# A change to a kernel

A Trainium2 kernel in Tile. Each change is traced through the code before it is run; then its result is given, and at the end why.

## The inputs

From the reference program:

~~~python
D_MODEL = 1024
BATCH = 1
SEQ = 256
DEPTH = 1
HEAD_DIM = 64
N_HEADS_TOTAL = D_MODEL // HEAD_DIM
N_HEADS_MOBA = N_HEADS_TOTAL // 2
N_HEADS_SWA = N_HEADS_TOTAL - N_HEADS_MOBA
N_KV_SWA = 2
GQA_GROUP = N_HEADS_SWA // N_KV_SWA
MIX_WIDTH = N_HEADS_TOTAL * HEAD_DIM
MOBA_BLOCK = 256
MOBA_TOPK = 3
MOBA_QCHUNK = 16
SWA_WINDOW = 128
N_BUCKETS = 32
MAX_DISTANCE = 128
D_FF = 4 * D_MODEL
EPS = 1e-6
W_A = N_HEADS_MOBA * HEAD_DIM
W_QB = N_HEADS_SWA * HEAD_DIM
W_KVB = N_KV_SWA * HEAD_DIM
D_IN = 3 * W_A + W_QB + 2 * W_KVB
MIX_WIDTH_2 = 256
CONV_K = 3
GMLP_GROUPS = 4
GMLP_CHUNK = 128
SB_HEADS = MIX_WIDTH_2 // HEAD_DIM
FOX_HEADS = MIX_WIDTH_2 // HEAD_DIM
Q_BLOCK = 128
N_BRANCH = 4
FFN_HIDDEN = -(-8 * D_MODEL // (3 * 256)) * 256
IN_SPLIT_SIZES = (MIX_WIDTH_2, MIX_WIDTH_2, MIX_WIDTH_2, 2 * MIX_WIDTH_2, MIX_WIDTH_2, MIX_WIDTH_2, MIX_WIDTH_2,
                  MIX_WIDTH_2, MIX_WIDTH_2, MIX_WIDTH_2, FOX_HEADS, N_BRANCH * D_MODEL)
def setup_inputs(seed=0):
    out = dict(first_inputs(seed))
    for name, value in second_inputs(seed + 1).items():
        if name != "x":
            out[name + "_2"] = value
    return out
def setup_inputs(seed=0):
    import zlib
    import numpy as np
    out = dict(_drawn_inputs(seed))
    spreads = {}
    factors = {'sinks': 6.327,
     'b1': 5.465,
     'b2': 8.0,
     'gmlp_ln_g_2': 6.344,
     'gmlp_ln_b_2': 26.21,
     'fox_q_norm_g_2': 8.0,
     'fox_k_norm_g_2': 8.0,
     'b_spatial_2': 3.483,
     'norm_ffn_g_2': 3.115}
    for name, (base, spread) in spreads.items():
        noise = np.random.default_rng([zlib.crc32(name.encode()), seed]).standard_normal(out[name].shape)
        drawn = base * np.exp(spread * noise) if base else spread * noise
        out[name] = __import__('jax').numpy.asarray(drawn.astype(out[name].dtype))
    for name, factor in factors.items():
        out[name] = (out[name] * factor).astype(out[name].dtype)
    return out
~~~

## The kernel

This version passes the check below. Parts that the changes do not touch are left out, as marked.

~~~python
from contextlib import ExitStack
import concourse.bass as bass
import concourse.tile as tile
from concourse import mybir
from concourse._compat import with_exitstack
F32 = mybir.dt.float32
F32R = mybir.dt.float32r
AF = mybir.ActivationFunctionType
ALU = mybir.AluOpType
AX = mybir.AxisListType
PSUM = bass.MemoryType.PSUM
DRAM = bass.MemoryType.DRAM
EPS = 1e-6
D = 1024
S = 256
BIG = 1e30
FMAX = 3.0e38
C_BADA = 0
C_G0 = 48
C_G2 = 56
C_B1 = 64
C_CONV = 96
C_FQ = 102
C_FK = 103
NCOL = 104
R_G1 = 0
R_G3 = 1024
R_LNG = 2048
R_LNB = 2304
R_SINK = 2560
R_BF = 2568
# ... lines 32 to 34 left out
R_GM = 5644
R_GF = 6668
R_C = 7692
NROW = 8716
# ... lines 39 to 43 left out
):
# ... lines 45 to 47 left out
    def free(ap):
        n = 1
        for z in ap.shape[1:]:
            n *= z
        return n
    def key_of(ap):
        return getattr(ap, "tensor", ap).name, getattr(ap, "offset", 0) // 1024
    class Paced:
        def __init__(self, engine, name, fixed, each, delay):
            self.engine, self.name, self.fixed, self.each, self.delay = engine, name, fixed, each, delay
        def __getattr__(self, op):
            f = getattr(self.engine, op)
            def call(*args, **kw):
                aps = [(k, z) for k, z in list(enumerate(args)) + list(kw.items()) if hasattr(z, "shape")]
                outs = [z for k, z in aps if k in ("out", "accum_out") or k == 0]
                n = free(outs[0])
                if self.name == "T":
                    lhs = kw["lhsT"] if "lhsT" in kw else args[1]
                    cost = n * self.each * (1 if lhs.dtype == F32R else 4)
                else:
                    cost = self.fixed + self.each * n
                if op == "dma_start":
                    cost = 4.0
                    now["dma"] = max(now["dma"], now["T"], now["V"]) + n * outs[0].shape[0] * 4 / 350e3
                begin = now[self.name]
                for _, z in aps:
                    by, t = written.get(key_of(z), ("", 0.0))
                    if by != self.name:
                        begin = max(begin, t)
                end = begin + cost
                now[self.name] = begin + 1.1 if op == "dma_start" else end
                if op == "tensor_tensor_reduce":
                    outs.append(aps[-1][1])
                for z in outs:
                    written[key_of(z)] = self.name, end + self.delay
                return f(*args, **kw)
            return call
    P = nc.sync
    G = Paced(nc.gpsimd, "G", 0.4, 2 / 960, 0.1)
    V = Paced(nc.vector, "V", 0.06, 1 / 960, 0.13)
    A = Paced(nc.scalar, "A", 0.2, 1 / 1400, 0.13)
    T = Paced(nc.tensor, "T", 0.0, 1 / 2400, 0.15)
    NRAW, NW, NADA, NADA0, SLACK = 3, 4, 2, 5, 1.0
    ALLP = slice(None)
    const = ctx.enter_context(tc.tile_pool(name="const", bufs=1))
    rawp = ctx.enter_context(tc.tile_pool(name="rawp", bufs=NRAW))
    wp = ctx.enter_context(tc.tile_pool(name="wp", bufs=NW))
    xp = ctx.enter_context(tc.tile_pool(name="xp", bufs=1))
    hp = ctx.enter_context(tc.tile_pool(name="hp", bufs=2))
    rowp = ctx.enter_context(tc.tile_pool(name="rowp", bufs=2))
    npool = ctx.enter_context(tc.tile_pool(name="npool", bufs=3))
    fullp = ctx.enter_context(tc.tile_pool(name="fullp", bufs=2))
    adap = ctx.enter_context(tc.tile_pool(name="adap", bufs=NADA))
    sm = ctx.enter_context(tc.tile_pool(name="sm", bufs=16))
    mmp = ctx.enter_context(tc.tile_pool(name="mmp", bufs=2, space=PSUM))
    bp = ctx.enter_context(tc.tile_pool(name="bp", bufs=4, space=PSUM))
    dram = ctx.enter_context(tc.tile_pool(name="dram", bufs=1, space=DRAM))
    ctx.enter_context(tc.manual_schedule())
    def small(name, n):
        return sm.tile([128, n], F32, name=name, tag="sm")
    def n4(name, n=1024):
        return npool.tile([128, n], F32, name=name, tag="n4")
    def row4(name):
        return rowp.tile([128, D], F32, name=name, tag="row4")
    def mm_tile():
        return mmp.tile([128, 1024], F32, name="mm", tag="mm")
    def b_tile():
        return bp.tile([128, 512], F32, name="b", tag="b")
    def sub(pair, *ix):
        return tuple(z[ix] for z in pair)
    def flat(pair):
        return tuple(z.rearrange("p k n -> p (k n)") for z in pair)
    specs = []
    at = {}
    def plan(key, nk, nn, pieces, kind="w"):
        at[key] = len(specs)
        specs.append((key, nk, nn, pieces, kind))
    def plan_cols(key, w, pieces, nn):
        for g in range(2):
            plan(key + (g,), 4, nn, [(off, n, w[g * 512:(g + 1) * 512, c0:c0 + n]) for off, n, c0 in pieces])
    def plan_rows(key, w, g, kind="w"):
        plan(key + (g,), 2, D, [(0, D, w[g * 256:(g + 1) * 256, :])], kind)
    units = []
    unit_at = {}
    def plan_ada(vec, fts, at=None):
        for ft in fts:
            unit_at[vec, ft] = len(units)
            units.append((vec, ft, len(specs) if at is None else at))
    for kp in range(4):
        for vec in (1, 0):
            plan_ada(vec, (2 * kp, 2 * kp + 1))
        plan(("qk", kp), 2, D, [(0, D, w_in[kp * 256:(kp + 1) * 256, 0:D])], "parts")
        plan(("vk", kp), 2, 768, [(off, n, w_in[kp * 256:(kp + 1) * 256, c0:c0 + n])
                                  for off, n, c0 in ((0, 512, 1024), (512, 256, 2048))])
    NSTART = len(specs)
    for g in range(2):
        plan(("qb", g), 4, 512, [(0, 512, w_in[g * 512:(g + 1) * 512, 1536:2048])], "swap")
    for g in range(4):
        plan_rows(("wo",), w_out, g, "raw")
    for k, at_ in enumerate((3,3,4,5,6,6,99,99)):
        plan_ada((2, 4, 3, 5)[k // 2], range(k % 2 * 4, k % 2 * 4 + 4), NSTART + at_)
    for i in range(8):
        plan_cols(("w1", i), w1, [(0, 512, i * 512)], 512)
        if i:
            for g in range(2):
                plan_rows(("w2",), w2, (i - 1) * 2 + g)
    for g in range(2):
        plan_rows(("w2",), w2, 14 + g)
    plan_cols(("f1",), w_in_2, [(0, 512, 2048)], 512)
    plan_cols(("f2",), w_in_2, [(0, 260, 2560)], 260)
    plan_cols(("sqk",), w_in_2, [(0, 512, 1280)], 512)
    plan_cols(("cbc",), w_in_2, [(0, 512, 0)], 512)
    plan_cols(("cxu",), w_in_2, [(0, 512, 512)], 512)
    plan_cols(("svv",), w_in_2, [(0, 256, 1792), (256, 256, 1024)], 512)
    for b in range(4):
        for i in range(2):
            plan_cols(("gate", b, i), w_in_2, [(0, 512, 2820 + b * D + i * 512)], 512)
            if i == (0 if b == 3 else 1):
                plan_rows(("wb",), w_branch, b)
    for g in range(4):
        plan_rows(("wo2",), w_out_2, g)
    NH = 2816
    NB = 11
    for i in range(NB):
        plan_cols(("wg", i), w_ffn_in, [(0, 256, i * 256), (256, 256, NH + i * 256)], 512)
        if i:
            plan_rows(("wf",), w_ffn_out, i - 1)
    plan_rows(("wf",), w_ffn_out, NB - 1)
    raws, split, adas = {}, {}, {}
    state = {"dma": 0, "next": 0, "half": 0, "live": 0, "raws": 0, "ada_dma": 0, "ada_next": 0, "freed": 0.0}
    arrives, spare = {}, []
    def arrival(nbytes):
        now["dma"] = max(now["dma"], now["T"], now["V"]) + nbytes / 350e3
        return now["dma"] + 2.2
    def fetch_w():
        i = state["dma"]
        if i >= len(specs):
            return False
        key, nk, nn, pieces, kind = specs[i]
        if kind == "raw":
            odd = key[-1] % 2
            if state["next"] < i or (not odd and state["live"] >= NW):
                return False
            state["live"] += 1 - odd
            state["next"] = i + 1
            raw = wp.tile([128, 2048], F32, name="wfull", tag=("whi", "wlo")[odd])
        elif state["raws"] >= NRAW:
            return False
        else:
            state["raws"] += 1
            raw = rawp.tile([128, 2048], F32, name="raw", tag="raw")[:, :nk * nn]
        r3 = raw.rearrange("p (k n) -> p k n", k=nk)
        if kind == "parts":
            for k in range(nk):
                P.dma_start(r3[:, k, :], pieces[0][2][k * 128:k * 128 + 128, :])
            pieces = []
        for off, n, src in pieces:
            P.dma_start(r3[:, :, off:off + n], src.rearrange("(k p) n -> p k n", p=128))
        arrives[i] = arrival(512 * nk * nn)
        if kind == "raw":
            split[i] = r3
            written[key_of(raw)] = "dma", arrives[i]
        else:
            raws[i] = raw
            written[key_of(raw)] = "dma", arrives[i]
        state["dma"] += 1
        return True
    def fetch_ada():
        i = state["ada_dma"]
        if i >= len(units):
            return False
        vec, ft, _ = units[i]
        if i < 16:
            if i - state["ada_next"] >= NADA0:
                return False
            raw = raw0.tile([128, D], F32, name="ada")
        else:
            if i - max(16, state["ada_next"]) >= (2 * NADA if i < 40 else NADA):
                return False
            if i < 40 and i % 4 >= NADA:
                if i == 18:
                    spare.append(hp.tile([128, 2048], F32, name="spare", tag="hlo"))
                raw = spare[0][:, i % 2 * D:i % 2 * D + D]
            else:
                raw = adap.tile([128, D], F32, name="ada")
        c0 = vec * D + ft * 128
        P.dma_start(raw, w_ada[c0:c0 + 128, :])
        adas[i] = raw, arrival(512 * D)
        written[key_of(raw)] = "dma", adas[i][1]
        state["ada_dma"] += 1
        return True
    def fetch():
        while True:
            i, j = state["ada_dma"], state["dma"]
            if i < 16 or j < NSTART:
                if not (fetch_ada() if i < len(units) and units[i][2] <= j else fetch_w()):
                    return
            else:
                ada_first = i < len(units) and units[i][2] <= j
                if not (fetch_ada() if ada_first else fetch_w() or units[i:] and units[i][2] > NSTART + 50 and fetch_ada()):
                    return
    def split_half():
        i, h = state["next"], state["half"]
        key, nk, nn, pieces, kind = specs[i]
        raw = raws[i]
        if h == 0:
            state["live"] += 1
            split[i] = tuple(wp.tile([128, 2048], F32R, name=n, tag=n)[:, :nk * nn] for n in ("whi", "wlo"))
        hi, lo = split[i]
        n = nk * nn // 2
        if kind == "swap":
            r3 = raw.rearrange("p (k n) -> p k n", k=nk)
            for k in range(nk // 2 * h, nk // 2 * h + nk // 2):
                ri = r3[:, k, :].rearrange("p (e j d) -> p j e d", e=2, d=64)
                h4 = hi[:, k * nn:(k + 1) * nn].rearrange("p (j e d) -> p j e d", e=2, d=64)
                l4 = lo[:, k * nn:(k + 1) * nn].rearrange("p (j e d) -> p j e d", e=2, d=64)
                A.copy(h4, ri)
                V.tensor_sub(l4, ri, h4.bitcast(F32))
        else:
            sl = slice(h * n, h * n + n)
            A.copy(hi[:, sl], raw[:, sl])
            V.tensor_sub(lo[:, sl], raw[:, sl], hi[:, sl].bitcast(F32))
        state["half"] = 1 - h
        if h:
            del raws[i]
            state["raws"] -= 1
            state["next"] += 1
            split[i] = (hi.rearrange("p (k n) -> p k n", k=nk), lo.rearrange("p (k n) -> p k n", k=nk))
            fetch()
    def ada_unit():
        i = state["ada_next"]
        vec, ft, _ = units[i]
        raw, _ = adas.pop(i)
        V.tensor_tensor_reduce(raw, raw, cbc, 1.0, colt[:, C_BADA + vec * 8 + ft:C_BADA + vec * 8 + ft + 1], ALU.mult,
                               ALU.add, mod[:, vec * 8 + ft:vec * 8 + ft + 1])
        state["ada_next"] += 1
        fetch()
    def modulation(vec, ft):
        while state["ada_next"] <= unit_at[vec, ft]:
            ada_unit()
    def bg():
        while state["paced"] and max(now["V"], now["A"]) < now["T"] + SLACK:
            i, j = state["next"], state["ada_next"]
            ada = j in adas and adas[j][1] <= now["T"]
            spl = i in raws and (state["half"] or (
                arrives[i] <= now["T"]
                and (state["live"] < NW - 1 or state["live"] < NW and state["freed"] + 1.0 <= now["T"])))
            if spl and not (ada and state["half"] == 0 and state["turn"]):
                split_half()
                state["turn"] = True
            elif ada:
                ada_unit()
                state["turn"] = False
            else:
                return
    state["turn"] = state["paced"] = False
    def W(*key):
        i = at[key]
        fetch()
        while state["next"] <= i:
            if state["dma"] <= state["next"]:
                ada_unit()
            else:
                split_half()
        return split[i]
    def done(*key):
        i = at[key]
        del split[i]
        if specs[i][4] != "raw" or key[-1] % 2:
            state["live"] -= 1
            state["freed"] = now["T"]
            fetch()
    def mm3(o, l, r, start, stop):
        lh, ll = l
        rh, rl = r
        T.matmul(out=o, lhsT=lh, rhs=rh, start=start, stop=False, skip_group_check=True)
        T.matmul(out=o, lhsT=lh, rhs=rl, start=False, stop=False, skip_group_check=True)
        T.matmul(out=o, lhsT=ll, rhs=rh, start=False, stop=stop, skip_group_check=True)
        bg()
    def prodB(o, w, c0, h, kts, nkt, first):
        for i, kt in enumerate(kts):
            mm3(o, sub(w, ALLP, i, slice(c0, c0 + 128)), sub(h, ALLP, kt, ALLP),
                start=(first and kt == 0), stop=(kt == nkt - 1))
    def prodA(o, w, c0, n, h, t, kts, nkt):
        for i, kt in enumerate(kts):
            mm3(o, sub(h, ALLP, kt, slice(t * 128, t * 128 + 128)), sub(w, ALLP, i, slice(c0, c0 + n)),
                start=(kt == 0), stop=(kt == nkt - 1))
    def quantaB(box, key, h, banks):
        def q(g, j):
            if g == 0 and j == 0:
                box["o"] = banks()
            if j == 0:
                box["w"] = W(*key, g)
            prodB(box["o"][j], box["w"], j * 128, h, range(g * 4, g * 4 + 4), 8, j % 2 == 0)
            if j == 3:
                done(*key, g)
        return [lambda g=g, j=j: q(g, j) for g in range(2) for j in range(4)]
    def mm_banks(box):
        def f():
            box["ps"] = mm_tile()
            return [box["ps"][:, j * 256:(j + 1) * 256] for j in range(4)]
        return f
    def weave(main, side):
        n, m = len(main), len(side)
        k = 0
        for i, q in enumerate(main):
            while k < m and k * n <= i * m:
                side[k]()
                k += 1
                bg()
            q()
            bg()
        while k < m:
            side[k]()
            k += 1
            bg()
    ph1a = ExitStack()
    biasp = ph1a.enter_context(tc.tile_pool(name="biasp", bufs=1))
    bias = [biasp.tile([128, 8, 256], F32, name=f"bias{i}") for i in range(2)]
    ph0 = ExitStack()
    raw0 = ph0.enter_context(tc.tile_pool(name="raw0", bufs=NADA0))
    xt = [xp.tile([128, D], F32, name=f"x{t}") for t in range(2)]
    colt = const.tile([128, NCOL], F32, name="colt")
# ... lines 371 to 376 left out
    mhalf = const.tile([128, 16], F32, name="mhalf")
    G.memset(mhalf, -0.5)
    ident = const.tile([128, 128], F32, name="ident")
# ... lines 380 to 382 left out
    ones = const.tile([128, 128], F32, name="ones")
    G.memset(ones, 1.0)
    def rstd(ss, n, count, name, more=None):
        v = small(name + "v", n)
        V.tensor_scalar(v, ss, 1.0 / count, EPS if more is None else more, op0=ALU.mult, op1=ALU.add)
        r = small(name + "r", n)
        G.tensor_tensor(r, v, mhalf[:, :n], op=ALU.pow)
        return r
    fetch()
    mod = const.tile([128, 48], F32, name="mod")
# ... lines 393 to 399 left out
    A1 = const.tile([128, 8], F32, name="A1")
    A2 = const.tile([128, 8], F32, name="A2")
    B1, B2 = mod[:, 0:8], mod[:, 24:32]
    def scales(vec, f0, n, dst, gain):
        modulation(vec, f0 + n - 1)
        V.scalar_tensor_tensor(dst[:, f0:f0 + n], mod[:, vec * 8 + f0:vec * 8 + f0 + n], 1.0,
                               colt[:, gain + f0:gain + f0 + n], op0=ALU.add, op1=ALU.mult)
    diag = {}
    def gates_diag(vec, half):
        modulation(vec, half * 4 + 3)
        dg = diag[half] = n4("dg", 512)
        for j in range(4):
            c = vec * 8 + half * 4 + j
            V.tensor_scalar(dg[:, j * 128:j * 128 + 128], ident, mod[:, c:c + 1], None, op0=ALU.mult)
    def gates_row(half, g):
        b = b_tile()
        T.matmul(out=b, lhsT=ones, rhs=diag.pop(half), start=True, stop=True)
        sl = slice(half * 512, half * 512 + 512)
        V.tensor_mul(g[:, sl], b, g[:, sl])
    def normed_T(xd, t, b4):
        xs, dg = xd
        for ft in range(8):
            c0 = (ft % 2) * 256 + t * 128
            T.matmul(out=b4[ft // 2][:, c0:c0 + 128], lhsT=xs[:, ft * 128:(ft + 1) * 128], rhs=dg, start=True, stop=True,
                     skip_group_check=True)
    def split_t(h, t, b4, a=None, b=None):
        ts = slice(t * 128, t * 128 + 128)
        for i in range(4):
# ... lines 428 to 433 left out
            full = fullp.tile([128, 256], F32, name="full")
            srcs = [b4[i][:, f * 256 + t * 128:f * 256 + t * 128 + 128] for f in range(2)]
            for f in range(2):
                ft = 2 * i + f
                A.activation(out=h[0][:, ft, ts], in_=srcs[f], func=AF.Identity, scale=a[:, ft:ft + 1],
                             bias=b[:, ft:ft + 1])
            for f in range(2):
                ft = 2 * i + f
                V.tensor_scalar(full[:, f * 128:f * 128 + 128], srcs[f], a[:, ft:ft + 1], b[:, ft:ft + 1], op0=ALU.mult,
                                op1=ALU.add)
            hi, lo = sub(h, ALLP, slice(2 * i, 2 * i + 2), ts)
            V.tensor_sub(lo, full.rearrange("p (f n) -> p f n", f=2), hi.bitcast(F32))
    def h_pair():
        return tuple(hp.tile([128, 2048], F32R, name=n, tag=n).rearrange("p (k n) -> p k n", n=256)
                     for n in ("hhi", "hlo"))
    def resid(t, y, gain):
        if gain is None:
            for i in range(2):
                sl = slice(i * 512, i * 512 + 512)
                V.tensor_add(xt[t][:, sl], y[:, sl], xt[t][:, sl])
            return
        tmp = n4("tmp")
        ss = small("ssy", 1)
        A.activation(out=tmp, in_=y, func=AF.Square, accum_out=ss)
        r = rstd(ss, 1, D, "ry")
        for i in range(2):
            sl = slice(i * 512, i * 512 + 512)
            V.tensor_mul(tmp[:, sl], y[:, sl], gain[:, sl])
        for i in range(2):
            sl = slice(i * 512, i * 512 + 512)
            V.scalar_tensor_tensor(xt[t][:, sl], tmp[:, sl], r, xt[t][:, sl], op0=ALU.mult, op1=ALU.add)
    def normed(t, grow):
        xn = n4("xn")
        ss = small("ssx", 2)
        for i in range(2):
            sl = slice(i * 512, i * 512 + 512)
            A.activation(out=xn[:, sl], in_=xt[t][:, sl], func=AF.Square, accum_out=ss[:, i:i + 1])
        def times_gain(i):
            if grow is not None:
                sl = slice(i * 512, i * 512 + 512)
                V.tensor_mul(xn[:, sl], xt[t][:, sl], grow[:, sl])
        s1 = small("ssum", 1)
        V.tensor_scalar(s1, ss[:, 0:1], 1.0 / D, EPS, op0=ALU.mult, op1=ALU.add)
        times_gain(0)
        r = rstd(ss[:, 1:2], 1, D, "rx", s1)
        times_gain(1)
        dg = fullp.tile([128, 256], F32, name="dg", tag="full")[:, :128]
        V.tensor_scalar(dg, ident, r, None, op0=ALU.mult)
        return (xt[t] if grow is None else xn), dg
    xTt = hp.tile([128, 2048], F32, name="xT", tag="hhi")
    xT = [xTt[:, 0:1024], xTt[:, 1024:2048]]
    pst = [[b_tile(), b_tile(), b_tile(), b_tile()]]
    for t in range(2):
        normed_T(normed(t, None), t, pst[0])
    for i in range(2):
        for j in range(2):
            A.copy(xT[i][:, j * 512:(j + 1) * 512], pst[0][i * 2 + j])
    rowc = const.tile([128, 524], F32, name="rowc")
    nsink = const.tile([128, 8], F32, name="nsink")
    sinkc = rowc[:, 512:520]
    dline = dram.tile([16, 32, 384], F32, name="dline")
    bl = b_tile()
    def bias_lines():
        T.matmul(out=bl[0:16, 0:384], lhsT=lin[:, 768:784], rhs=lin[:, 0:384], start=True, stop=False)
        T.matmul(out=bl[0:16, 0:384], lhsT=ident[0:32, 0:16], rhs=lin[:, 384:768], start=False, stop=True)
    def bias_copies():
        A.copy(lin[0:16, 0:384], bl[0:16, 0:384])
        G.dma_start(dline, lin[0:16, 0:384].unsqueeze(1).to_broadcast([16, 32, 384]))
    def bias_tiles(h0):
        for a in range(4):
            src = bass.AP(tensor=dline.tensor, offset=dline.offset + h0 * 32 * 384 + 127 - 32 * a,
                          ap=[[383, 32], [32 * 384, 8], [1, 256]])
            P.dma_start(bias[h0 // 8][32 * a:32 * a + 32], src)
        written[key_of(bias[h0 // 8])] = "dma", arrival(1 << 20)
    def small_rows():
        G.dma_start(G1, rows[:, R_G1:R_G1 + D].to_broadcast([128, D]))
        G.dma_start(rowc, rows[:, R_LNG:R_LNG + 524].to_broadcast([128, 524]))
    h1 = h_pair()
    psq, psk = mm_tile(), mm_tile()
    psva = [b_tile(), b_tile()]
    pskv = b_tile()
    ph1 = ExitStack()
    for kp in range(4):
        scales(1, kp * 2, 2, A1, C_G0)
        modulation(0, kp * 2 + 1)
        if kp == 2:
            bias_copies()
        fulls = []
        for ft in (kp * 2, kp * 2 + 1):
            src = xT[ft // 4][:, (ft % 4) * 256:(ft % 4 + 1) * 256]
            fulls.append(fullp.tile([128, 256], F32, name="full"))
            A.activation(out=h1[0][:, ft, :], in_=src, func=AF.Identity, scale=A1[:, ft:ft + 1], bias=B1[:, ft:ft + 1])
            V.tensor_scalar(fulls[-1], src, A1[:, ft:ft + 1], B1[:, ft:ft + 1], op0=ALU.mult, op1=ALU.add)
        for ft in (kp * 2, kp * 2 + 1):
            V.tensor_sub(h1[1][:, ft, :], fulls[ft % 2], h1[0][:, ft, :].bitcast(F32))
        if kp == 3:
            bias_tiles(0)
        w = W("qk", kp)
        wv = W("vk", kp)
        if kp == 0:
            bias_lines()
        if kp == 3:
            ph0.close()
            p1 = ph1.enter_context(tc.tile_pool(name="p1", bufs=1))
            u4 = ph1.enter_context(tc.tile_pool(name="u4", bufs=3))
            ap_ = ph1.enter_context(tc.tile_pool(name="ap", bufs=3))
            def t4(name):
                return u4.tile([128, 1024], F32, name=name, tag="u4")
            qaT, kaT = t4("qaT"), t4("kaT")
            state["paced"] = True
        for ps, c in ((psq, 0), (psk, 512)):
            for k in range(2):
                for j in range(4):
                    mm3(ps[:, j * 256:(j + 1) * 256], sub(w, ALLP, k, slice(c + j * 128, c + j * 128 + 128)),
                        sub(h1, ALLP, kp * 2 + k, ALLP), start=(kp == 0 and k == 0 and j % 2 == 0), stop=(kp == 3 and k == 1))
            if kp == 3:
                if c == 0:
                    A.activation(out=qaT, in_=psq, func=AF.Copy, scale=0.125)
                else:
                    V.tensor_copy(kaT, psk)
        done("qk", kp)
        for k in range(2):
            for j in range(2):
                mm3(pskv[:, j * 256:(j + 1) * 256], sub(wv, ALLP, k, slice(512 + j * 128, 640 + j * 128)),
                    sub(h1, ALLP, kp * 2 + k, ALLP), start=(kp == 0 and k == 0 and j == 0), stop=(kp == 3 and k == 1))
        for t in range(2):
            for k in range(2):
                mm3(psva[t], sub(h1, ALLP, kp * 2 + k, slice(t * 128, t * 128 + 128)), sub(wv, ALLP, k, slice(0, 512)),
                    start=(kp == 0 and k == 0), stop=(kp == 3 and k == 1))
        done("vk", kp)
    vt = [p1.tile([128, 640], F32, name=f"v{t}") for t in range(2)]
    kbT = p1.tile([128, 256], F32, name="kbT")
    vbT = fullp.tile([128, 256], F32, name="vbT", tag="full")
    A.copy(kbT, pskv[:, 0:256])
    A.copy(vbT, pskv[:, 256:512])
    A.copy(vt[0][:, 0:512], psva[0])
    A.copy(vt[1][:, 0:512], psva[1])
    def turn_v():
        b = b_tile()
        for t in range(2):
            T.transpose(b[:, t * 128:t * 128 + 128], vbT[:, t * 128:t * 128 + 128], ident)
        for t in range(2):
            A.copy(vt[t][:, 512:640], b[:, t * 128:t * 128 + 128])
    class Soft:
        def __init__(self, q, k, v0, v1, bias, o, fin, init=FMAX, sink=None, extra=None, pool=None):
            self.__dict__.update(locals())
        def prepare(self):
            self.ex = self.extra() if self.extra else None
        def scores(self):
            q, k = self.q(), self.k()
            ex = self.ex
            s = self.s = b_tile()
            T.matmul(out=s[:, 0:256], lhsT=q[:, 128:256], rhs=k, start=True, stop=ex is None, skip_group_check=True)
            if ex is not None:
                lt, c = ex
                T.matmul(out=s[:, 0:128], lhsT=lt[:, 128:256], rhs=c[:, 128:256], start=False, stop=False,
                         skip_group_check=True)
                T.matmul(out=s[:, 0:256], lhsT=lt[:, 256:384], rhs=c, start=False, stop=True, skip_group_check=True)
            T.matmul(out=s[:, 256:384], lhsT=q[:, 0:128], rhs=k[:, 0:128], start=True, stop=ex is None,
                     skip_group_check=True)
            if ex is not None:
                T.matmul(out=s[:, 256:384], lhsT=lt[:, 0:128], rhs=c[:, 128:256], start=False, stop=True,
                         skip_group_check=True)
        def rows(self):
            s = self.s
            sb = self.sb = self.pool.tile([128, 384], F32, name="S", tag="S", bufs=2)
            nm = self.nm = small("nm", 2)
            V.tensor_tensor_reduce(sb[:, 0:256], s[:, 0:256], self.bias, -1.0, self.init, ALU.add, ALU.min, nm[:, 0:1])
            V.tensor_tensor_reduce(sb[:, 256:384], s[:, 256:384], self.bias[:, 128:256], -1.0, self.init, ALU.add,
                                   ALU.min, nm[:, 1:2])
        def act(self):
            sb, nm = self.sb, self.nm
            p = self.p = self.pool.tile([128, 384], F32, name="P", tag="P")
            den = self.den = small("den", 2)
            A.activation(out=p[:, 0:256], in_=sb[:, 0:256], func=AF.Exp, scale=-1.0, bias=nm[:, 0:1],
                         accum_out=den[:, 0:1])
            A.activation(out=p[:, 256:384], in_=sb[:, 256:384], func=AF.Exp, scale=-1.0, bias=nm[:, 1:2],
                         accum_out=den[:, 1:2])
            if self.sink is not None:
                self.es = small("es", 2)
                A.activation(out=self.es, in_=nm, func=AF.Exp, bias=self.sink)
        def norm(self):
            p, den = self.p, self.den
            if self.sink is not None:
                V.tensor_add(den, den, self.es)
            rd = small("rd", 2)
            V.reciprocal(rd, den)
            V.tensor_scalar(p[:, 0:256], p[:, 0:256], rd[:, 0:1], None, op0=ALU.mult)
            V.tensor_scalar(p[:, 256:384], p[:, 256:384], rd[:, 1:2], None, op0=ALU.mult)
        def turn(self):
            p = self.p
            pt = b_tile()
            T.transpose(pt[:, 0:128], p[:, 256:384], ident)
            T.transpose(pt[:, 128:256], p[:, 0:128], ident)
            T.transpose(pt[:, 256:384], p[:, 128:256], ident)
            self.pt = self.pool.tile([128, 384], F32, name="PT", tag="PT", bufs=2)
            A.copy(self.pt, pt[:, 0:384])
        def weigh(self):
            o = self.o()
            v0, v1 = self.v0(), self.v1()
            T.matmul(out=o[:, 0:256], lhsT=v0, rhs=self.pt[:, 0:256], start=True, stop=False, skip_group_check=True)
            T.matmul(out=o[:, 128:256], lhsT=v1, rhs=self.pt[:, 256:384], start=False, stop=True,
                     skip_group_check=True)
            if self.fin:
                self.fin()
    class Stick(Soft):
        def rows(self):
            s = self.s
            z = self.z = self.pool.tile([128, 384], F32, name="S", tag="S", bufs=2)
            V.tensor_add(z[:, 0:256], s[:, 0:256], self.bias)
            V.tensor_add(z[:, 256:384], s[:, 256:384], self.bias[:, 128:256])
        def act(self):
            self.p = self.pool.tile([128, 384], F32, name="P", tag="P")
            A.activation(out=self.p, in_=self.z, func=AF.Sigmoid)
            self.om = self.pool.tile([128, 384], F32, name="om", tag="om", bufs=2)
            A.activation(out=self.om, in_=self.z, func=AF.Sigmoid, scale=-1.0)
        def norm(self):
            be, om = self.p, self.om
            cp = self.pool.tile([128, 386], F32, name="cp", tag="cp", bufs=1)
            V.memset(cp[:, 256:257], 1.0)
            V.memset(cp[:, 385:386], 1.0)
            V.tensor_tensor_scan(cp[:, 255::-1], om[:, 255::-1], om[:, 255::-1], 1.0, ALU.mult, ALU.min)
            V.tensor_tensor_scan(cp[:, 384:256:-1], om[:, 383:255:-1], om[:, 383:255:-1], 1.0, ALU.mult, ALU.min)
            V.tensor_mul(be[:, 0:256], be[:, 0:256], cp[:, 1:257])
            V.tensor_mul(be[:, 256:384], be[:, 256:384], cp[:, 258:386])
    def steps(heads):
        n = len(heads)
        heads[0].prepare()
        def step(i):
            if i < n:
                heads[i].scores()
            if 0 <= i - 1 < n:
                heads[i - 1].act()
            if i < n:
                heads[i].rows()
            if 0 <= i - 1 < n:
                heads[i - 1].norm()
            if i + 1 < n:
                heads[i + 1].prepare()
            if 0 <= i - 2 < n:
                heads[i - 2].turn()
            if 0 <= i - 3 < n:
                heads[i - 3].weigh()
        return [lambda i=i: step(i) for i in range(n + 3)]
    def split_out(dst, ix, src):
        if not isinstance(dst, tuple):
            A.copy(dst[:, ix, :], src)
            return
        hi, lo = sub(dst, ALLP, ix, ALLP)
        A.copy(hi, src)
        V.tensor_sub(lo, src, hi.bitcast(F32))
    def pair_out(dst, ix):
        box = {}
        def o(e):
            if e == 0:
                box["o"] = b_tile()
            return box["o"][64 * e:64 * e + 64, :]
        return [(lambda: o(0), None), (lambda: o(1), lambda: split_out(dst, ix, box["o"][:, 0:256]))]
    at1 = hp.tile([128, 2048], F32, name="at1", tag="hhi").rearrange("p (k n) -> p k n", n=256)
    box = {}
    heads = []
    for j in range(8):
        outs = pair_out(at1, j)
        for e in range(2):
            h = 2 * j + e
            pr = slice(64 * e, 64 * e + 64)
            if j < 4:
                cs = slice(j * 256, j * 256 + 256)
                heads.append(Soft(lambda pr=pr, cs=cs: qaT[pr, cs], lambda pr=pr, cs=cs: kaT[pr, cs],
                                  lambda h=h: vt[0][:, h * 64:h * 64 + 64], lambda h=h: vt[1][:, h * 64:h * 64 + 64],
                                  bias[h // 8][:, h % 8, :], *outs[e], pool=ap_))
            else:
                kv = (h - 8) // 4
                kr = slice(64 * kv, 64 * kv + 64)
                cs = slice((h % 4) * 256, (h % 4) * 256 + 256)
                c0 = 512 + kv * 64
                heads.append(Soft(lambda kr=kr, cs=cs: box["qbT"][kr, cs], lambda kr=kr: kbT[kr, :],
                                  lambda c0=c0: vt[0][:, c0:c0 + 64], lambda c0=c0: vt[1][:, c0:c0 + 64],
                                  bias[h // 8][:, h % 8, :], *outs[e], init=nsink[:, h - 8:h - 7], sink=sinkc[:, h - 8:h - 7],
                                  pool=ap_))
    att = steps(heads)
    qb_q = quantaB(box, ("qb",), h1, mm_banks(box))
    def qb_out():
        V.tensor_scalar(nsink, sinkc, -1.0, None, op0=ALU.mult)
        box["qbT"] = t4("qbT")
        A.activation(out=box["qbT"], in_=box["ps"], func=AF.Copy, scale=0.125)
    def fin_g1(half):
        gates_row(half, G1)
    def fin_2(vec, half):
        if vec == 4:
            scales(4, half * 4, 4, A2, C_G2)
        else:
            modulation(3, half * 4 + 3)
    main = qb_q + [qb_out]
    main.insert(4, lambda: [bias_tiles(8), small_rows()])
    main.insert(6, turn_v)
    weave(main, att[:8])
    ys = []
    def q_wo(g, t, i):
        if g == 0 and i == 0:
            ys.append(mm_tile())
        w = W("wo", g)
        for half in range(2):
            T.matmul(out=ys[t][:, half * 512:half * 512 + 512], lhsT=at1[:, g * 2 + i, t * 128:t * 128 + 128],
                     rhs=w[:, i, half * 512:half * 512 + 512], start=(g == 0 and i == 0), stop=(g == 3 and i == 1),
                     skip_group_check=True)
            bg()
    main = [lambda i=i: q_wo(0, 0, i) for i in range(2)]
    main += [lambda i=i: q_wo(1, 0, i) for i in range(2)]
    weave(main, att[8:14])
    main = [lambda i=i: q_wo(2, 0, i) for i in range(2)]
    main += [lambda i=i: q_wo(0, 1, i) for i in range(2)]
    main += [lambda: done("wo", 0)]
    for q in (att[14], att[15], main[0], main[1], att[16], main[2], att[17], main[3], main[4],
              lambda: [gates_diag(2, 0), gates_diag(2, 1)], att[18]):
        q()
        bg()
    ph1.close()
    ph1a.close()
    def rest_of_y(quanta0, quanta1, last, gain, a, b, grow):
        h = h_pair()
        for q in quanta0:
            q()
        resid(0, ys[0], gain)
        xn0 = normed(0, grow)
        for q in quanta1:
            q()
        b4 = [b_tile() for _ in range(4)]
        normed_T(xn0, 0, b4)
        split_t(h, 0, b4, a, b)
        for q in last:
            q()
        def second():
            resid(1, ys[1], gain)
            xn1 = normed(1, grow)
            def end():
                normed_T(xn1, 1, b4)
                split_t(h, 1, b4, a, b)
            return end
        return h, second
    h2, second = rest_of_y(
        [lambda i=i: q_wo(3, 0, i) for i in range(2)] + [lambda: [fin_g1(0), fin_g1(1)]],
        [lambda i=i: q_wo(1, 1, i) for i in range(2)] + [lambda: done("wo", 1)]
        + [lambda i=i: q_wo(2, 1, i) for i in range(2)] + [lambda: done("wo", 2), lambda: [fin_2(4, 0), fin_2(4, 1), fin_2(3, 1)]]
        + [lambda: q_wo(3, 1, 0)], [lambda: q_wo(3, 1, 1), lambda: done("wo", 3)], G1, A2, B2, None)
    def firstA(keys, n, h, second, evac=None, fill=None):
        pss = [mm_tile() for _ in keys]
        ends = second()
        ws = {}
        for t in range(2):
            if t == 1:
                ends()
            for ps, key, m in zip(pss, keys, n):
                for g in range(2):
                    if t == 0:
                        ws[key, g] = W(*key, g)
                    prodA(ps[:, t * 512:t * 512 + m], ws[key, g], 0, m, h, t, range(g * 4, g * 4 + 4), 8)
                    if t == 1:
                        done(*key, g)
                        if g == 0 and fill:
                            fill()
            if evac:
                evac(pss, t)
        return pss
    c3 = ctx.enter_context(tc.tile_pool(name="c3", bufs=1))
    fmask = c3.tile([128, 256], F32, name="fmask")
    smask = c3.tile([128, 256], F32, name="smask")
    tri = c3.tile([128, 128], F32, name="tri")
    cu = c3.tile([128, 256], F32, name="cu")
    wsp = c3.tile([128, 4, 128], F32, name="wsp")
    bsp = c3.tile([128, 2, 128], F32, name="bsp")
    def masks():
        G.memset(fmask, 0.0)
        G.affine_select(out=fmask, in_=fmask, pattern=[[-1, 256]], compare_op=ALU.is_ge, fill=-BIG, base=128,
                        channel_multiplier=1)
        G.memset(smask, 0.0)
        G.affine_select(out=smask, in_=smask, pattern=[[-1, 256]], compare_op=ALU.is_ge, fill=-BIG, base=127,
                        channel_multiplier=1)
        G.affine_select(out=tri, in_=ones, pattern=[[1, 128]], compare_op=ALU.is_ge, fill=0.0, base=0,
# ... lines 813 to 822 left out
    f4 = ph2.enter_context(tc.tile_pool(name="f4", bufs=1))
    oner = const.tile([128, 128], F32R, name="oner")
    b2p = f4.tile([128, D], F32R, name="b2p")
    ua = n4("ua").rearrange("p (t n) -> p t n", t=2)
    bb = []
    def evac1(pss, t):
        A.copy(ua[:, t, :], pss[0][:, t * 512:t * 512 + 512])
    def turn1(t):
        if t == 0:
            bb.extend([b_tile(), b_tile()])
        for f in range(4):
            c0 = (f % 2) * 256 + t * 128
            T.transpose(bb[f // 2][:, c0:c0 + 128], ua[:, t, f * 128:f * 128 + 128], ident)
    firstA([("w1", 0)], [512], h2, second, evac1, lambda: turn1(0))
    def u_pair():
        return tuple(f4.tile([128, 1024], F32R, name=n, bufs=2).rearrange("p (k n) -> p k n", n=256)
                     for n in ("uh", "ul"))
    def hidden(i, banks):
        r = f4.tile([128, 1024], F32, name="r")
        sq = f4.tile([128, 1024], F32, name="sq")
# ... lines 843 to 860 left out
    def b2_into(ys):
        for t in range(2):
            for half in range(2):
                T.matmul(out=ys[t][:, half * 512:half * 512 + 512], lhsT=oner, rhs=b2p[:, half * 512:half * 512 + 512],
                         start=True, stop=False, skip_group_check=True)
    masks()
    def fin_g2(half):
        gates_row(half, G2)
    def yacc(ys, key, g, t, u, k0, stop):
        w = W(key, g)
        for k in range(2):
            for half in range(2):
                mm3(ys[t][:, half * 512:half * 512 + 512], sub(u, ALLP, k0 + k, slice(t * 128, t * 128 + 128)),
                    sub(w, ALLP, k, slice(half * 512, half * 512 + 512)), start=False, stop=(stop and k == 1))
    def b_banks(box):
        def f():
            box["bb"] = [b_tile(), b_tile()]
            return [box["bb"][j // 2][:, (j % 2) * 256:(j % 2) * 256 + 256] for j in range(4)]
        return f
# ... lines 880 to 909 left out
    def end1(j, g):
        yacc(ys, "w2", j * 2 + g, 1, us[j], g * 2, (j, g) == (7, 1))
        done("w2", j * 2 + g)
    h3, second = rest_of_y(
        [lambda j=j, g=g: yacc(ys, "w2", j * 2 + g, 0, us[j], g * 2, (j, g) == (7, 1)) for j, g in last],
        [lambda j=j, g=g: end1(j, g) for j, g in last[:3]], [lambda: end1(*last[3])], G2, None, None, gm)
    ph2.close()
    ph3 = ExitStack()
    k2 = ph3.enter_context(tc.tile_pool(name="k2", bufs=12))
    ap3 = ph3.enter_context(tc.tile_pool(name="ap3", bufs=2))
    def t2(name, dt=F32):
        return k2.tile([128, 512], dt, name=name, tag="k2")
    def y_pair(name):
        return tuple(t2(name + e, F32R).rearrange("p (k n) -> p k n", n=256) for e in "hl")
# ... lines 924 to 935 left out
    lf = const.tile([128, 8], F32, name="lf")
# ... lines 937 to 945 left out
    def fox_T():
        for p_ in range(2):
            b = b_tile()
            for t in range(2):
                for f in range(2):
                    c0 = t * 512 + p_ * 256 + f * 128
                    T.transpose(b[:, f * 256 + t * 128:f * 256 + t * 128 + 128], fn[:, c0:c0 + 128], ident)
            z = t2(("fqT", "fkT")[p_])
            A.activation(out=z, in_=b, func=AF.Copy, scale=gq if p_ == 0 else colt[:, C_FK:C_FK + 1])
            fqk.append(z)
    y_d = y_pair("yd")
    def decay(h):
        lt = ap3.tile([128, 384], F32, name="lt", tag="om")
        V.tensor_scalar(lt[:, 0:128], tri, lf[:, h:h + 1], None, op0=ALU.mult)
        V.tensor_scalar(lt[:, 128:256], ones, lf[:, h:h + 1], None, op0=ALU.mult)
        V.tensor_scalar(lt[:, 256:384], tri, lf[:, 4 + h:5 + h], None, op0=ALU.mult)
        return lt, cu
    heads = []
    for j in range(2):
        outs = pair_out(y_d, j)
        for e in range(2):
            h = 2 * j + e
            pr = slice(64 * e, 64 * e + 64)
            cs = slice(j * 256, j * 256 + 256)
            heads.append(Soft(lambda pr=pr, cs=cs: fqk[0][pr, cs], lambda pr=pr, cs=cs: fqk[1][pr, cs],
                              lambda h=h: fv[:, h * 64:h * 64 + 64], lambda h=h: fv[:, 256 + h * 64:256 + h * 64 + 64],
                              fmask, *outs[e], extra=lambda h=h: decay(h), pool=ap3))
    fox = steps(heads)
    sx = {}
# ... lines 975 to 982 left out
    def cbc_out():
        cx["cb"], cx["cc"] = t2("cbT"), t2("ccT")
        A.copy(cx["cb"], cx["ps"][:, 0:512])
        V.tensor_copy(cx["cc"], cx["ps"][:, 512:1024])
# ... lines 987 to 989 left out
    def split_prod(dst, a, b):
        hi, lo = flat(dst)
        full = t2("yfull")
        V.tensor_mul(full, a, b)
        A.copy(hi, full)
        V.tensor_sub(lo, full, hi.bitcast(F32))
    xc = npool.tile([128, 2, 258], F32, name="xc", tag="n4")
# ... lines 997 to 1049 left out
    for j in range(2):
        outs = pair_out(y_c, j)
        for e in range(2):
            h = 2 * j + e
            pr = slice(64 * e, 64 * e + 64)
            cs = slice(j * 256, j * 256 + 256)
            heads.append(Stick(lambda pr=pr, cs=cs: sT[0][pr, cs], lambda pr=pr, cs=cs: sT[1][pr, cs],
                               lambda h=h: sv[:, h * 64:h * 64 + 64], lambda h=h: sv[:, 256 + h * 64:256 + h * 64 + 64],
                               smask, *outs[e], pool=ap3))
    stick = steps(heads)
# ... lines 1060 to 1062 left out
    for b, yb in ((0, y_a), (1, y_b), (2, y_c), (3, y_d)):
        gates = {}
        def gate(i):
            gx = {}
            weave(quantaB(gx, ("gate", b, i), h3, mm_banks(gx)), side.get((b, i), []))
            gates[i] = row4("gate")
            A.activation(out=gates[i], in_=gx["ps"], func=AF.Sigmoid)
        def branch(i):
# ... lines 1071 to 1076 left out
            if b == 0:
                V.tensor_mul(merged[i], gates[i], ps)
            elif b < 3:
                V.tensor_mul(gates[i], gates[i], ps)
                V.tensor_add(merged[i], merged[i], gates[i])
# ... lines 1082 to 1103 left out
    def q_wo2(g, t):
        if g == 0:
            ys.append(mm_tile())
        w = W("wo2", g)
        for i in range(2):
            for half in range(2):
                mm3(ys[t][:, half * 512:half * 512 + 512], sub(mh, ALLP, g * 2 + i, slice(t * 128, t * 128 + 128)),
                    sub(w, ALLP, i, slice(half * 512, half * 512 + 512)), start=(g == 0 and i == 0),
                    stop=(g == 3 and i == 1))
        if t == 1:
            done("wo2", g)
    h4, second = rest_of_y([lambda g=g, t=t: q_wo2(g, t) for g, t in ((0, 0), (1, 0), (0, 1), (2, 0), (3, 0))],
                           [lambda g=g: q_wo2(g, 1) for g in (1, 2)],
                           [lambda: q_wo2(3, 1)], None, None, None, gf)
    ph4 = ctx.enter_context(tc.tile_pool(name="ph4", bufs=2))
    def m_split(full):
        m = tuple(ph4.tile([128, 512], F32R, name=n).rearrange("p (k n) -> p k n", n=256) for n in ("mh", "ml"))
        mhi, mlo = flat(m)
        A.copy(mhi, full)
        V.tensor_sub(mlo, full, mhi.bitcast(F32))
        return m
    sg0 = ph4.tile([128, 512], F32, name="sg")
    fu0 = ph4.tile([128, 512], F32, name="fu")
    bb = []
    def evac4(pss, t):
        ts = slice(t * 256, t * 256 + 256)
        A.activation(out=sg0[:, ts], in_=pss[0][:, t * 512:t * 512 + 256], func=AF.Silu)
        V.tensor_mul(fu0[:, ts], sg0[:, ts], pss[0][:, t * 512 + 256:t * 512 + 512])
    def turn4(t):
        if t == 0:
            bb.append(b_tile())
        for f in range(2):
            T.transpose(bb[0][:, f * 256 + t * 128:f * 256 + t * 128 + 128],
                        fu0[:, t * 256 + f * 128:t * 256 + f * 128 + 128], ident)
    firstA([("wg", 0)], [512], h4, second, evac4, lambda: turn4(0))
    ms = {}
    ys = None
    def yacc4(i, t, stop):
        w = W("wf", i)
        for half in range(2):
            for k in range(2):
                mm3(ys[t][:, half * 512:half * 512 + 512], sub(ms[i], ALLP, k, slice(t * 128, t * 128 + 128)),
                    sub(w, ALLP, k, slice(half * 512, half * 512 + 512)), start=(i == 0 and k == 0),
                    stop=(stop and k == 1))
    for i in range(1, NB):
# ... lines 1149 to 1157 left out
        sg = ph4.tile([128, 512], F32, name="sg")
        A.activation(out=sg, in_=hb["bb"][0], func=AF.Silu)
        fu = ph4.tile([128, 512], F32, name="fu")
# ... lines 1161 to 1168 left out
    for t in range(2):
        yacc4(NB - 2, t, False)
        yacc4(NB - 1, t, True)
        for i in range(2):
            sl = slice(i * 512, i * 512 + 512)
            fo = ph4.tile([128, 512], F32, name="fo")
# ... lines 1175 to 1190 left out
def kernel(**inputs):
# ... lines 1192 to 1196 left out
    I = {k: np.asarray(v) for k, v in inputs.items()}
    def fcol(a):
        return np.ascontiguousarray(a).reshape(-1, 128).T
# ... lines 1200 to 1232 left out
    for name, a in given.items():
        a = np.ascontiguousarray(a)
        arrays[f"in_{name}_dram"] = a
        args.append(nc.dram_tensor(f"in_{name}_dram", a.shape, _mybir.dt.from_np(a.dtype), kind="ExternalInput").ap())
    args.append(nc.dram_tensor("out_0_dram", (S, D), F32, kind="ExternalOutput").ap())
# ... lines 1238 to 1242 left out
~~~

## The check

Each version is built for the chip and then run in the instruction-level simulator with its race detector on. The run must end, and the outputs must be finite and agree with the reference within bounds. A version can fail by a data race, a semaphore race, a deadlock, NaN or inf, wrong values, a read of memory that it has not written, or a refusal by the build. The simulator fills memory that was never written with NaN and refuses most reads of bytes that still belong to an earlier tile. Tile gives a tile its slot at its first write; tiles of one tag take their slots in the order in which the code first writes them, while other ready work may be reordered; a deadlock over slots is found when the kernel is built.

## Change 1, to the kernel above

~~~diff
--- before.py
+++ after.py
@@ -144,7 +144,7 @@
         plan(("qb", g), 4, 512, [(0, 512, w_in[g * 512:(g + 1) * 512, 1536:2048])], "swap")
     for g in range(4):
         plan_rows(("wo",), w_out, g, "raw")
-    for k, at_ in enumerate((3,3,4,5,6,6,99,99)):
+    for k, at_ in enumerate((2,2,3,3,4,5,99,99)):
         plan_ada((2, 4, 3, 5)[k // 2], range(k % 2 * 4, k % 2 * 4 + 4), NSTART + at_)
     for i in range(8):
         plan_cols(("w1", i), w1, [(0, 512, i * 512)], 512)
@@ -211,6 +211,10 @@
             raws[i] = raw
             written[key_of(raw)] = "dma", arrives[i]
         state["dma"] += 1
+        if i == at["vk", 3]:
+            bias_tiles(0)
+        elif key == ("wo",1):
+            bias_tiles(8)
         return True
     def fetch_ada():
         i = state["ada_dma"]
@@ -516,7 +520,7 @@
     for kp in range(4):
         scales(1, kp * 2, 2, A1, C_G0)
         modulation(0, kp * 2 + 1)
-        if kp == 2:
+        if kp == 1:
             bias_copies()
         fulls = []
         for ft in (kp * 2, kp * 2 + 1):
@@ -526,8 +530,6 @@
             V.tensor_scalar(fulls[-1], src, A1[:, ft:ft + 1], B1[:, ft:ft + 1], op0=ALU.mult, op1=ALU.add)
         for ft in (kp * 2, kp * 2 + 1):
             V.tensor_sub(h1[1][:, ft, :], fulls[ft % 2], h1[0][:, ft, :].bitcast(F32))
-        if kp == 3:
-            bias_tiles(0)
         w = W("qk", kp)
         wv = W("vk", kp)
         if kp == 0:
@@ -725,7 +727,7 @@
         else:
             modulation(3, half * 4 + 3)
     main = qb_q + [qb_out]
-    main.insert(4, lambda: [bias_tiles(8), small_rows()])
+    main.insert(4, small_rows)
     main.insert(6, turn_v)
     weave(main, att[:8])
     ys = []
~~~

### Trace

1. Hunks in order:
- The `plan_ada` thresholds become 2,2,3,3,4,5. This alters when the units of `mod` vectors 2, 4 and 3 are fetched (`adap` slots and the `hlo` spare).
- `fetch_w` calls `bias_tiles(0)` after spec ("vk",3) and `bias_tiles(8)` after ("wo",1). These write `bias[0]` and `bias[1]` from `dline` on the sync queue.
- `bias_copies` moves from kp 2 to kp 1 (`lin`, `bl`, `dline`).
- The explicit `bias_tiles(0)` at kp 3 goes.
- The main list keeps only `small_rows` at index 4.

2. Names. `at` inside `fetch_w` is the outer dict, since only `plan_ada` has a parameter of that name. `plan_rows(("wo",), ...)` makes the key `("wo", 1)`, so the `elif` matches. `bias_tiles` is defined after the first `fetch()`. That call stops at three raws (specs 0 to 2), so index 7 is not reached before the definition.

3. Is `dline` written before `bias_tiles(0)` reads it? ("vk",3) is spec 7. With NRAW = 3, fetching 7 needs specs 0 to 4 split. Before kp 3 `paced` is False, so splits happen only in `W`. At kp 1 the splits reach 3. At kp 2 the modulation brings `ada_next` to 12, units 12 to 15 go first, then spec 6. Splitting spec 4 in `W("qk", 2)` releases spec 7. `bias_copies` ran at kp 1, one trip earlier, and `bias_lines` at kp 0. The writer precedes the reader in the code, so Tile has the dependency to order them.

4. Can the earlier copy spoil `lin`? Both matmuls of `bias_lines` read `lin` at kp 0, and `A.copy(lin[0:16, 0:384], bl[...])` follows them. `bl` holds its bank from kp 0 and is read sooner than before. The load of `lin` is left out, but `bias_lines` did not move. Closed.

5. Can the sync queue block itself? The bias DMA waits for the gpsimd DMA, which waits for a ScalarE copy, which waits for kp 0 matmuls. None of these needs a load queued behind the bias DMA, so there is no cycle. `bias0` and `bias1` are separate names in a `bufs=1` pool opened before `ph0`.

6. Unit slots. Units 16 to 39 carry thresholds 10 (eight), 11 (eight), 12 (four), 13 (four). Unit 16 may now be fetched when j = 10, during kp 3. Units 18 and 19 use the spare, the second `hlo` tile beside h1's; `bufs=2` holds both. h2's `hlo` comes third and takes h1's slot after the qb products. Units use `adap` or the spare, never `raw0`, so `ph0.close()` is unaffected.

7. Is `bias[1]` written before its first read? The first reader is `att[8]`, whose `heads[8].rows()` reads `bias[1][:, 0, :]`. In `weave(main, att[8:14])`, i = 0 gives k*n = 0 <= 0, so `att[8]` precedes `q_wo(0, 0, 0)`. `W("wo", 0)` therefore cannot force the fetch first.
At j = 11 units 24 to 31 go first; unit 31 needs 31 - ada_next < 4, so ada_next >= 28. Twelve units (16 to 27) must pass through `bg` before then.

8. Estimate with the Paced clock, in µs from the start of kp 3's products. Kp 3 takes about 9. The first weave adds 32 mm3 of 0.32 (10.2), about nineteen attention groups of 0.64 (12.2) and `turn_v`, ending near 32 plus stalls. VectorE work after about 10: rows 4.2, norms 4.1, qb split 2.4, leaving roughly 13, or 11 to 12 units of 1.13. DMA arrivals at 1.5 each, plus one 3 µs `wo` load and `small_rows`, put unit 27 near 30 to 32. The margin is thin; stalls of TensorE lengthen the window. The order is fixed at build time, but hand arithmetic does not settle it.

9. Other consequences. `W("wo", 0)` with dma = next runs `ada_unit` on a fetched unit; both qb pairs are done, so `live` permits the fetch. `modulation` still forces vectors 2, 4 and 3 before use. `small_rows` still precedes `qb_out`'s read of `sinkc`.

10. Weighing: the `dline` order, slots and queue close. The riskiest access is `bias[1]` in `att[8]`; a late ("wo",1) fetch would make it a read of unwritten memory (G). The line `while state["paced"] and max(now["V"], now["A"]) < now["T"] + SLACK` is what should drain the twelve units in time. Nothing printed shows it fails, and the estimate sits at the boundary, so the forecast leans to a pass with that reservation.

Verdict before the run: it passes the check (chance of passing: 60 in 100).

### Result

The version read memory that it had not written, or went out of bounds.

~~~text
RuntimeError: Attempt to read data for sbuf tensor bias1_99 (id: 7) accessed memory that's uninitialized
~~~

## Trying a fix

Steps 7 and 10 name this access: `bias1_99` is `bias[1]`, read unwritten by `heads[8].rows()`. The message gives only its id, 7. The repair needs a trigger forced before `att[8]`: `W("qb", 1)` forces the ("qb", 1) fetch in the first weave; even ("wo", 0) sits behind units 16 to 23.

~~~diff
--- before.py
+++ after.py
@@ -214,5 +214,5 @@
         if i == at["vk", 3]:
             bias_tiles(0)
-        elif key == ("wo",1):
+        elif key == ("qb", 1):
             bias_tiles(8)
         return True
~~~

Spec 9 is fetched when spec 6 is split in `W("qk", 3)`. No unit threshold holds it, since all later ones are at least 10. `bias_copies` has run at kp 1, and `bias[1]` has its own slot, so the write precedes `att[8]` in the code. The added arrival shifts the paced order of units and splits, and a second fault could show there; the slot counts checked leave that risk small. Chance of passing: 90 in 100.

The patched version passed the check.

The run confirms that the fetch of ("qb", 1) writes `bias[1]` before its reader, with the new unit thresholds kept; the patched version was not run on a chip. The patch cures the fault. It gives up placing the second bias load behind ("wo", 1). One slip in the cause: "The message gives only its id, 7" is false, since it also prints the name `bias1_99` and says "uninitialized".

## Why change 1 failed

The deciding rule is from the code: `bg()` consumes a unit only where its clock test allows, and no line forces the fetch of ("wo",1) before `att[8]`. Before the change, `bias_tiles(8)` stood in `main` itself, at a fixed place ahead of the reader. A chip is harmed too: the instruction order is fixed when the kernel is built, so the softmax would add whatever bytes `bias1` held (not run).

The trace in hindsight. Step 7 reached the place: `att[8]` precedes `q_wo(0, 0, 0)`, and twelve units must pass through `bg`. Its arithmetic recounts correctly. Step 8 went wrong: it put unit 27 "near 30 to 32" against a window ending "near 32", called the margin thin, and let that stand as protection. Its own figures (32 less 10, less 10.7 of VectorE work) leave 11.3 µs, or 12.3 with `SLACK`: ten units of 1.13, not "roughly 13, or 11 to 12". It budgeted VectorE work only, although `bg` also tests `now["A"]`, and it took "1.5 each" without the 2.2 that `arrival` adds to every load.

Step 10 then named the `while state["paced"]` line as what "should drain" the units. That line only permits work and returns when nothing is ready; it forces nothing. Searching for a forced fetch of ("wo",1) before `att[8]` would have found none: `W("wo", 1)` comes only with `q_wo(1, 0, 0)`. The patched version uses a fetch that is forced in time.

Step 2 is also wrong on where the first `fetch()` stops: unit 5 has threshold 2 and `i - state["ada_next"] >= NADA0` refuses it, so the call ends with specs 0 and 1 fetched, not at three raws; its conclusion still holds.

To carry over. When a write moves from a fixed place in program order into a prefetch callback, find the line that forces that prefetch before the first reader. A pacing estimate that merely allows it, with units queued ahead of it, is no guarantee.
